# A change to a kernel

A Trainium2 kernel in raw Bass. Each change is traced through the code before it is run; then its result is given, and at the end why.

## The inputs

From the reference program:

~~~python
D_MODEL = 1024
BATCH = 1
SEQ = 256
DEPTH = 1
GRID_W = 64
CTX_LEN = 256
N_Q_HEADS = 8
N_KV_HEADS = 2
HEAD_DIM = 64
GROUP = N_Q_HEADS // N_KV_HEADS
ATTN_DIM = N_Q_HEADS * HEAD_DIM
KV_DIM = N_KV_HEADS * HEAD_DIM
CONV_DIM = D_MODEL - ATTN_DIM
MIX_DIM = ATTN_DIM + CONV_DIM
CONV_K = 3
OFF_K = ATTN_DIM
OFF_V = OFF_K + KV_DIM
OFF_B = OFF_V + KV_DIM
OFF_C = OFF_B + CONV_DIM
OFF_U = OFF_C + CONV_DIM
MIX_IN_DIM = OFF_U + CONV_DIM
D_FF = 2816
N_MOD = 9
ROPE_THETA = 10000.0
Q_BLOCK = 128
ATTN_SCALE = HEAD_DIM ** -0.5
EPS = 1e-6
A_GROUPS = 4
A_GROUP_DIM = 128
A_WIDTH = A_GROUPS * A_GROUP_DIM
CHUNK = 128
N_HEADS = 4
HEAD_DIM_2 = 128
B_WIDTH = N_HEADS * HEAD_DIM_2
KV_LATENT = 256
ROT_DIM = HEAD_DIM_2 // 4
IDX_HEADS = 4
IDX_DIM = 64
IDX_ROT = IDX_DIM // 4
TOPK_MAX = 256
ROPE_THETA_2 = 500000.0
N_BRANCHES = 2
PEER_HEADS = 8
PEER_KEY_DIM = 256
PEER_HALF = PEER_KEY_DIM // 2
N_KEYS = 128
N_EXPERTS = N_KEYS * N_KEYS
PEER_TOPK = 16
PEER_BLOCK = 128
def setup_inputs(seed=0):
    out = dict(first_inputs(seed))
    for name, value in second_inputs(seed + 1).items():
        if name != "x":
            out[name + "_2"] = value
    return out
def setup_inputs(seed=0):
    import zlib
    import numpy as np
    out = dict(_drawn_inputs(seed))
    spreads = {}
    factors = {'norm_ffn1': 3.909,
     'q_norm': 5.591,
     'k_norm': 5.942,
     'attn_out_norm': 3.184,
     'conv_out_norm': 3.26,
     'norm_ffn2': 3.898,
     'norm1_g_2': 2.845,
     'v_norm_g_2': 26.821,
     'v_norm_b_2': 25.757,
     'kv_norm_g_2': 8.0,
     'q_norm_g_2': 8.0,
     'k_norm_g_2': 8.0,
     'norm2_g_2': 37.784,
     'spatial_b_2': 3.754}
    for name, (base, spread) in spreads.items():
        noise = np.random.default_rng([zlib.crc32(name.encode()), seed]).standard_normal(out[name].shape)
        drawn = base * np.exp(spread * noise) if base else spread * noise
        out[name] = __import__('jax').numpy.asarray(drawn.astype(out[name].dtype))
    for name, factor in factors.items():
        out[name] = (out[name] * factor).astype(out[name].dtype)
    return out
~~~

## The kernel

This version passes the check below. Parts that the changes do not touch are left out, as marked.

~~~python
from contextlib import ExitStack
import numpy as np
import concourse.bass as bass
from concourse import mybir
F32 = mybir.dt.float32
U32 = mybir.dt.uint32
I32 = mybir.dt.int32
FR = mybir.dt.float32r
ALU = mybir.AluOpType
ACT = mybir.ActivationFunctionType
AX = mybir.AxisListType.X
EPS = 1e-6
BIG = 1e30
NS = 8
NSP = 4
AHEAD = 3
RAWS = 8
# ... lines 18 to 24 stand in the diff
KC = {}
KCN = 0
for _n, _w in [("ident", 128), ("pick", 2), ("ones", 128), ("perm2", 128), ("perm3", 128), ("both", 128), ("perm4", 128),
               ("cosn", 128), ("sinn", 128), ("gqk", 256), ("cap", 512), ("iota", 16), ("inv2", 1), ("inv3", 1)]:
    KC[_n] = (KCN, KCN + _w)
# ... lines 30 to 36 left out
class Tally:
    def __init__(self, sem, step=1):
        self.sem, self.step, self.n, self.value, self.counted = sem, step, 0, {}, False
    def to(self, *name):
        self.n += 1
        self.value[name] = self.n * self.step
        return self.sem, self.step
    def also(self, *name):
        self.value[name] = self.n * self.step
    def at(self, *name):
        return self.sem, self.value[name] if self.counted else self.value.get(name, self.step)
    def now(self):
        return self.sem, self.n * self.step
class Once:
    def __init__(self, e):
        self.e, self.met = e, {}
    def wait_ge(self, sem, value):
        if self.met.get(sem.name, 0) < value:
            self.met[sem.name] = value
            self.e.wait_ge(sem, value)
# ... lines 57 to 63 left out
        self.of = {}
        self.restart()
    def restart(self):
        self.turn, self.held, self.use, self.i = list(range(6)), set(), {}, 0
    def order(self, turn):
        self.turn, self.i = list(turn), 0
# ... lines 70 to 75 left out
        before, self.use[b], self.of[key] = self.use.get(b), key, b
# ... lines 77 to 92 left out
OPEN_DVE = [("root", 0), ("lo", 0), ("made", 0), ("scaled", 0), ("low", 0), ("made", 1), ("scaled", 1), ("lo", 1), ("low", 1)]
for _j in range(2, 8):
    OPEN_DVE += [("made", _j), ("scaled", _j)] + [("lo", _j)] * (_j < 4) + [("low", _j)]
# ... lines 96 to 103 left out
                + [(d, 256, 512) for d in range(JOINT, 8)])
    return [(d, 0, 512 if st_ == "f1" else 256) for d in range(8)]
def mix_order():
    out = [("proj", "q", c) for c in range(4)] + [("copy", "q"), ("proj", "kv", 0), ("rope", "q", 0), ("rope", "q", 1)]
    out += [("proj", "kv", 1), ("copy", "k"), ("turn", "q", 0), ("turn", "q", 1), ("sums",), ("rope", "k"), ("proj", "gc", 0),
# ... lines 109 to 124 stand in the diff
            out.append(fillers.pop(0))
# ... lines 126 to 133 stand in the diff
        0: [("unscaled", "ki", 0)],
        1: [("rope2", "qi", 0), ("rope2", "qi", 1), ("unscaled", "ck", 0)],
        2: [("rope2", "ki", 0), ("roped2", "qi", 0), ("unscaled", "ck", 1), ("csq",)],
        3: [("roped2", "ki", 0), ("roped2", "qi", 1), ("csum",)],
        4: [("ix", i, p) for p in range(2) for i in range(2)] + [("cnorm",)],
# ... lines 139 to 149 left out
        16: [("pt", 0), ("div", 1), ("soft", 2), ("pick", 1, 7)],
        17: [("pt", 1), ("div", 2), ("soft", 3), ("pick", 1, 8)],
# ... lines 152 to 182 left out
    at = {0: [("query", 4, 0, 128), ("query", 5, 0, 128)], 9: [("query", 6, 0, 128)], 10: [("query", 7, 0, 128)],
          11: [("norm", 1)], 12: [("turn_h", 1, 0), ("turn_h", 1, 1)]}
# ... lines 185 to 190 left out
    at = {}
    for hd, c in ((1, 0), (2, 5), (3, 13), (4, 22), (5, 28), (6, 34), (7, 40)):
# ... lines 193 to 195 left out
    for hd in range(2, 8):
        at.update({8 * (hd + 5) + p: ("route", 1, hd, p) for p in range(5)})
    return at
def peer_order(early, later):
# ... lines 200 to 234 left out
    for g in range(256):
        t, k = divmod(g, 128)
        at, n = min(free)
        free.remove((at, n))
        if g:
            free.append((g // 2 + 1, n))
        times, before = use.get(n, (0, None))
# ... lines 242 to 244 left out
def program(nc, T, out, dbg=None):
    ctx = ExitStack()
    with ctx:
        def sb(name, shape, dt=F32):
            return ctx.enter_context(nc.sbuf_tensor(name, shape, dt))
        def sem(name):
            return ctx.enter_context(nc.semaphore(name))
        mm, ac, dv, po = (Tally(sem(n)) for n in ("pe_group", "act_result", "dve_result", "pool_result"))
        s_hi, s_lo = sem("high_part"), sem("low_part")
        s_w = [sem(f"weights_in{i}") for i in range(NS)]
        s_a = [sem(f"ada_rows_in{i}") for i in range(3)]
# ... lines 256 to 262 stand in the diff
        ring = sb("ring", [128, NS, 1024])
        with ExitStack() as once:
            WR, HR, AR = (once.enter_context(nc.sbuf_tensor(n, [128, w], FR))
                          for n, w in (("WR", 8192), ("HR", 8192), ("AR", 11264)))
        WF, HF, AA = (sb(n, [128, w]) for n, w in (("WF", 8192), ("HF", 8192), ("AF", 11264)))
# ... lines 268 to 271 left out
        AB = sb("AB", [128, 6144])
# ... lines 273 to 285 left out
        def C(n):
            return cv[:, CV[n][0]:CV[n][1]]
        def K(n):
            return kc[:, KC[n][0]:KC[n][1]]
# ... lines 290 to 293 left out
        def R(a, b_):
            return Rf[:, 256 * a:256 * b_]
# ... lines 296 to 298 left out
        BA = C("b_ada")
        bc = AB[:, 4096:5632].rearrange("p (i c) -> p i c", i=3)
        wsp = AB[:, 5632:6144]
        posi = AB[:, 3328:3584].bitcast(I32)
# ... lines 303 to 307 left out
        kvN = AA[:, 1024:2048].rearrange("p (t c) -> p t c", t=4)
# ... lines 309 to 311 left out
        gb = AA[:, 4608:5632].rearrange("p (j t) -> p j t", j=4)
        pad = AA[:, 5632:5632 + 4 * 258]
        pz = pad.rearrange("p (j t) -> p j t", j=4)
        cs = AA[:, 6664:7688].rearrange("p (j t) -> p j t", j=4)
        Pb = AA[:, 7688:9736].rearrange("p (j s) -> p j s", j=4)
# ... lines 317 to 323 stand in the diff
        MX = [(MXR[:, 0, k, :], MXR[:, 1, k, :]) for k in range(8)]
        cvw = C("conv")
        raw = [AR[:, o:o + 2064].rearrange("p (k c) -> p k c", k=8) for o in (8960, 6656)]
        ft = AB[:, 0:2048].rearrange("p (k t) -> p k t", k=8)
        def act_view(st_, js):
# ... lines 329 to 396 left out
        W, TILES = [], {}
# ... lines 398 to 424 left out
                tile(T["mo" + s[1]][s[2]], 8, 128, "out", s[1], s[2])
# ... lines 426 to 472 left out
        def halves(m):
            _, nk, cols = W[m]
# ... lines 475 to 480 left out
        def bank_of(*key):
            return psum[banks.of.get(key, 0)]
# ... lines 483 to 493 left out
        items = [(n // 8, n % 8) for n in range(16)]
# ... lines 495 to 498 left out
        def tensor_program(e):
            q = Once(e)
            banks.restart()
            def bank(*key):
                b, before = banks.take(key)
                if before:
                    q.wait_ge(*emptied(before))
                return psum[b]
# ... lines 507 to 610 left out
            def ffn(st_, N, rounds):
                for rn, js in enumerate(rounds):
                    Ar = act_view(st_, js)
                    if st_ == "f2":
                        for ks in (range(0, 6), range(6, 8)):
                            for w in ("gate", "up"):
# ... lines 617 to 620 left out
                                for k in ks:
                                    q.wait_ge(*dv.at("mo", "raw", k))
# ... lines 623 to 650 left out
            for s in MIX:
# ... lines 652 to 679 left out
                elif s[0] == "turn":
                    o = bank(*s)
                    if s[1] == "q":
                        q.wait_ge(*dv.at("roped", "q", s[2]))
                        for j in range(4):
                            x = e.transpose(o[:, 128 * j:128 * j + 128], qN[:, s[2], 128 * j:128 * j + 128], K("ident"))
                    else:
                        q.wait_ge(*dv.at("roped", "k"))
                        for t_ in range(4):
                            x = e.transpose(o[:, 128 * t_:128 * t_ + 128], kvN[:, t_, 0:128], K("ident"))
                    x.then_inc(*mm.to(*s))
                elif s[0] == "front":
                    i, hd = items[s[1]]
                    a = slice(64 * (hd % 2), 64 * (hd % 2) + 64)
                    o = bank("s", s[1])
                    q.wait_ge(*ac.at("turn", "q", i))
                    q.wait_ge(*ac.at("turn", "k"))
                    e.matmul(o[:, :], qT[a, i, 128 * (hd // 2):128 * (hd // 2) + 128], kT[a, :],
                             start=True, stop=True).then_inc(*mm.to("s", s[1]))
                elif s[0] == "back":
                    o = bank("pt", s[1])
                    q.wait_ge(*ac.at("ps", "s", s[1]))
                    for k in range(4):
# ... lines 703 to 728 stand in the diff
                        bank("mo", c)
                        banks.held.add(banks.of["mo", c])
                    o = bank_of("mo", c)
                    m = last_tile(*s)
                    q.wait_ge(s_lo, m + 1)
                    wh, wl = halves(m)
                    for d in range(2):
                        for k in range(4):
                            if w == "c":
                                q.wait_ge(*dv.at("mx", k))
                            else:
                                q.wait_ge(*dv.at("mxa", 0))
                                q.wait_ge(*dv.at("mxa", 1))
# ... lines 742 to 744 left out
                    mm.also("out", w, c)
# ... lines 746 to 760 left out
            for s in SEC:
# ... lines 762 to 791 left out
                elif s[0] == "rope2":
# ... lines 793 to 795 left out
                    if w == "qi":
                        e.matmul(o[:, 0:256], K("perm3"), qi[:, j, :], start=True, stop=True).then_inc(*mm.to("rope", w, j))
# ... lines 798 to 971 left out
        def scalar_program(e):
            q = Once(e)
            done = [0]
            def hi(upto):
                while done[0] < min(upto + 1, NW):
                    m = done[0]
                    done[0] += 1
                    _, nk, cols = W[m]
# ... lines 980 to 985 left out
            def evac(dst, key, src):
                q.wait_ge(*mm.at(*key))
                e.copy(dst, src).then_inc(*ac.to("ps", *key))
                ac.also(*key)
            def root(key, r):
                q.wait_ge(*dv.at("recip", *key))
                e.activation(r, r, ACT.Sqrt).then_inc(*ac.to("root", *key))
# ... lines 993 to 1060 left out
            def squares(key, k, src, ready, first, via):
# ... lines 1062 to 1066 left out
                e.activation(first if k == 0 else via[0](k), src, ACT.Square).then_inc(*ac.to("sq", key, k))
            def mix_high(t_, k):
                a = slice(256 * t_, 256 * t_ + 256)
                q.wait_ge(*dv.at("mix", "f", k, t_))
                e.activation(Hp(k, a.start, a.stop)[0], F[:, k % 3, a], ACT.Identity,
                             bias=M[:, 24 + k, t_:t_ + 1]).then_inc(*ac.to("mix", "hi", k, t_))
            def squares_f1(d, a):
# ... lines 1074 to 1081 left out
                if d < 7:
                    q.wait_ge(*dv.at("f1", "x", d, a))
                    q.wait_ge(*(po.at("sq", "f1", JOINT - 1) if d == JOINT else po.at("sq", key, d - 1)))
                    e.activation(sq(2 + t_, 3 + t_), XT[:, d, a:a + 256], ACT.Square).then_inc(*ac.to("sq", key, d))
# ... lines 1086 to 1095 left out
            for s in MIX:
# ... lines 1097 to 1101 left out
                elif s[0] == "copy":
                    w, dst = ("q", qN) if s[1] == "q" else ("kv", kvN.rearrange("p (b t) c -> p b (t c)", b=2))
                    q.wait_ge(*mm.at(w, 3 if w == "q" else 1))
                    for b in range(2):
                        e.copy(dst[:, b, :], bank_of(w, b)[:, :]).then_inc(*ac.to("ps", w, b))
                    q.wait_ge(*ac.now())
                    if w == "q":
                        q.wait_ge(*dv.at("mix", "h", 7, 1))
                        for i in range(2):
                            e.activation(F[:, i, :], qN[:, i, :], ACT.Square).then_inc(*ac.to("sq", "q", i))
                    else:
                        e.activation(F[:, 2, :].rearrange("p (t c) -> p t c", t=4), kvN[:, :, 0:128], ACT.Square).then_inc(
# ... lines 1114 to 1116 left out
                elif s[0] == "turn":
                    evac(qT[:, s[2], :] if s[1] == "q" else kT, s, bank_of(*s)[:, :])
                elif s[0] == "front":
                    n = s[1]
                    if n >= 4:
                        q.wait_ge(*mm.at("pt", n - 4))
                    q.wait_ge(*dv.at("nm", n))
                    e.activation(Pb[:, n % 4, :], bank_of("s", n)[:, :], ACT.Exp, bias=hs[:, 72 + n:73 + n],
                                 scale=hs[:, 24 + n:25 + n], accum_out=hs[:, 88 + n:89 + n]).then_inc(*ac.to("ps", "s", n))
                elif s[0] == "back":
                    n = s[1]
                    if n >= 4:
                        q.wait_ge(*mm.at("pv", n - 4))
                    evac(PT[:, n % 4, :, :], ("pt", n), bank_of("pt", n)[:, :].rearrange("p (k q) -> p k q", k=4))
                elif s[0] == "csq":
                    j = s[1]
                    q.wait_ge(*dv.at("conv", j))
# ... lines 1134 to 1160 stand in the diff
                            q.wait_ge(*dv.at("mo", "x", d))
                            e.activation(raw[0][:, d, 0:256], XT[:, d, 0:256], ACT.Copy, scale=co[:, d, 0:1]).then_inc(
                                *ac.to("raw hi", d))
                        for d in (2 * s[2], 2 * s[2] + 1):
                            squares("mo", d, XT[:, d, 0:256], dv.at("mo", "x", d), sq(0, 1),
                                    (lambda k: sq(1 + (k - 1) % 3, 2 + (k - 1) % 3), 3, "mo"))
            hi_for("f2", "gate", 0)
            root(("mo",), R(2, 3))
            def squares_f2(d, a):
                q.wait_ge(*dv.at("f2", "x", d, 0))
                e.activation(raw2[d][0], XT[:, d, 0:256], ACT.Copy, scale=co[:, d, 1:2]).then_inc(*ac.to("raw2 hi", d))
# ... lines 1172 to 1175 left out
                for key, first, scale, o in (("f2", 0, 1.0, 0), ("f2g", 1, C("g_fin")[:, d:d + 1], 1)):
# ... lines 1177 to 1186 left out
            for k in range(8):
# ... lines 1188 to 1190 left out
                e.copy(H256[k][0], F[:, k % 3, 0:256]).then_inc(*ac.to("sec hi", k))
            for s in SEC:
                if s[0] == "proj":
# ... lines 1194 to 1198 left out
                    if w == "q2":
                        q.wait_ge(*mm.at(w, j))
                        e.activation(q2sq[:, j, :], o, ACT.Square).then_inc(*ac.to("sq", "q2", j))
                        e.activation(q2[:, j, :], o, ACT.Copy, scale=C("qn2")).then_inc(*ac.to("ps", "q2", j))
# ... lines 1203 to 1220 left out
                elif s[0] == "csq":
                    q.wait_ge(*dv.at("ck", 0))
                    e.activation(sq(0, 1), ck[:, 0, :], ACT.Square).then_inc(*ac.to("sq", "ck"))
# ... lines 1224 to 1227 left out
                elif s[0] == "kv":
                    q.wait_ge(*mm.at("k2", 0))
                    e.activation(sq(2, 3), bank_of("k2", 0)[:, 0:256], ACT.Square).then_inc(*ac.to("sq", "k2"))
                    e.activation(k2, bank_of("k2", 0)[:, 0:256], ACT.Copy, scale=C("kn2")).then_inc(*ac.to("ps", "k2", 0))
# ... lines 1232 to 1241 left out
                elif s[0] == "exp":
# ... lines 1243 to 1246 left out
                    e.activation(P_, P_, ACT.Exp, bias=small[:, c + 1:c + 2], scale=1.0,
                                 accum_out=small[:, c + 2:c + 3]).then_inc(*ac.to("exp2", n))
# ... lines 1249 to 1267 left out
            for s in PEER:
# ... lines 1269 to 1299 left out
                elif s[0] == "exp":
# ... lines 1301 to 1303 left out
                    e.activation(gate[:, t_, 16 * hd:16 * hd + 16], best[:, 8 * t_ + hd, :], ACT.Exp,
                                 bias=small[:, c:c + 1], scale=rt_[:, 0:1] if t_ == hd == 0 else 1.0,
                                 accum_out=small[:, c + 1:c + 2]).then_inc(*ac.to("gexp", t_, hd))
# ... lines 1307 to 1331 left out
        def vector_program(e):
            q = Once(e)
            done, ada, junked = [0], [16], []
            def lo(upto):
                while done[0] < min(upto + 1, NW):
                    m = done[0]
                    done[0] += 1
                    _, nk, cols = W[m]
# ... lines 1340 to 1371 left out
            def recip(key, r, N, inv, mul=None):
                q.wait_ge(*mm.at("rms", *key))
                src = bank_of("rms", *key)[:, 0:N]
                if mul is None:
                    e.tensor_scalar(r, src, inv, EPS, ALU.mult, ALU.add).then_inc(*dv.to("ps", "rms", *key))
                else:
                    q.wait_ge(*dv.now())
                    e.scalar_tensor_tensor(out=r, in0=src, scalar=inv, in1=mul, op0=ALU.mult, op1=ALU.mult).then_inc(
                        *dv.to("ps", "rms", *key))
                    q.wait_ge(*dv.now())
                    e.tensor_scalar(r, r, EPS, None, ALU.add).then_inc(*dv.to("eps", *key))
                q.wait_ge(*dv.now())
                e.reciprocal(r, r).then_inc(*dv.to("recip", *key))
# ... lines 1385 to 1392 left out
                e.tensor_copy(dst[0], src).then_inc(*dv.to(*name, "hi"))
                q.wait_ge(*dv.now())
                e.tensor_tensor(dst[1], src, dst[0].bitcast(F32), ALU.subtract).then_inc(*dv.to(*name))
            def low_shifted(key, k, f, ns, sh):
                for s in range(ns):
                    a = slice(256 * s, 256 * s + 256)
                    hi, low = Hp(k, a.start, a.stop)
# ... lines 1400 to 1417 left out
                e.tensor_tensor(S(2 * i), S(2 * i), S(2 * i + 1), ALU.add).then_inc(*dv.to("sq", "x", i))
# ... lines 1419 to 1470 left out
                                e.tensor_tensor(g_, g_, og[:, 0:256], ALU.add).then_inc(*dv.to("ps", st_, "gate", j))
                                dv.also("shift", "gate", j)
                                q.wait_ge(*ac.at("low part", "up", j))
                                e.tensor_tensor(u_, u_, ou[:, 0:256], ALU.add).then_inc(*dv.to("ps", st_, "up", j))
# ... lines 1475 to 1482 left out
                            e.tensor_copy(raw_shift(j, 0), og[:, 256:257]).then_inc(*dv.to("ps", st_, "gate", j))
# ... lines 1484 to 1486 left out
                            e.tensor_copy(raw_shift(j, 1), ou[:, 256:257]).then_inc(*dv.to("ps", st_, "up", j))
# ... lines 1488 to 1544 left out
                e.tensor_scalar(r, bank_of("rms", "f1", t_)[:, 0:256], 1.0 / 1024, EPS, ALU.mult, ALU.add).then_inc(
                    *dv.to("ps", "rms", "f1", t_))
# ... lines 1547 to 1555 left out
            def mix_low(t_, k):
                a = slice(256 * t_, 256 * t_ + 256)
                hi, low = Hp(k, a.start, a.stop)
# ... lines 1559 to 1593 left out
                e.tensor_tensor(tmp, src, sin, ALU.mult).then_inc(*dv.to("ps", "rope", *key))
# ... lines 1595 to 1627 left out
            for s in MIX:
# ... lines 1629 to 1644 left out
                elif s[0] == "sums":
                    for i in range(2):
                        e.reduce_sum(hs[:, 8 * i:8 * i + 8], F[:, i, :].rearrange("p (h d) -> p h d", h=8), AX).then_inc(
                            *dv.to("sums", i))
                    q.wait_ge(*ac.at("sq", "k"))
                    e.reduce_sum(hs[:, 16:24], F[:, 2, :].rearrange("p (h d) -> p h d", h=8), AX).then_inc(*dv.to("sums", 2))
                    q.wait_ge(*dv.now())
                    e.tensor_scalar(hs[:, 0:24], hs[:, 0:24], 1.0 / 64, EPS, ALU.mult, ALU.add).then_inc(*dv.to("sums", 3))
                    q.wait_ge(*dv.now())
                    e.reciprocal(hs[:, 0:24], hs[:, 0:24]).then_inc(*dv.to("recip", "heads"))
                elif s[0] == "rope":
                    kx = kvN[:, :, 0:128].rearrange("p t (h d) -> p t h d", h=2)
                    q.wait_ge(*ac.at("root", "heads"))
# ... lines 1658 to 1661 left out
                    e.tensor_scalar(hs[:, 24:40], hs[:, 0:16], 0.125, None, ALU.mult).then_inc(*dv.to("scales"))
                    e.tensor_scalar(hs[:, 40:56], hs[:, 0:16], -0.125, None, ALU.mult).then_inc(*dv.to("scales"))
                    q.wait_ge(*dv.at("k scaled", 3))
                    for t_ in (2, 3):
                        e.tensor_tensor(kx[:, t_, :, :], kx[:, t_, :, :],
                                        gqk[:, 2, :].unsqueeze(1).broadcast_to([128, 2, 64]), ALU.mult).then_inc(
# ... lines 1668 to 1670 left out
                elif s[0] == "front":
                    n = s[1]
                    q.wait_ge(*mm.at("s", n))
                    e.reduce_max(hs[:, 56 + n:57 + n], bank_of("s", n)[:, :], AX).then_inc(*dv.to("max", n))
                    q.wait_ge(*dv.now())
                    e.tensor_tensor(hs[:, 72 + n:73 + n], hs[:, 56 + n:57 + n], hs[:, 40 + n:41 + n], ALU.mult).then_inc(
                        *dv.to("nm", n))
                elif s[0] == "conv":
# ... lines 1679 to 1683 left out
                    elif part == 1:
                        for i in (1, 2):
                            q.wait_ge(*dv.at("conv", j, i - 1))
                            e.scalar_tensor_tensor(out=cs[:, j, :], in0=pz[:, j, i:i + 256],
                                                   scalar=cvw[:, 3 * j + i:3 * j + i + 1], in1=cs[:, j, :], op0=ALU.mult,
                                                   op1=ALU.add).then_inc(*dv.to("conv", j, i))
                    else:
                        q.wait_ge(*dv.at("conv", j, 2))
                        q.wait_ge(*ac.at("gb", j))
                        e.tensor_tensor(cs[:, j, :], cs[:, j, :], gb[:, j, :], ALU.mult).then_inc(*dv.to("conv", j))
                elif s[0] == "cn" and s[1] == 0:
                    last_square("c", cs[:, 3, :], sq(3, 4), dv.at("conv", 3))
                elif s[0] == "cn" and s[1] == 1:
                    recip(("c",), R(0, 1), 256, 1.0 / 512)
                elif s[0] == "cn":
                    k = s[2]
                    q.wait_ge(*ac.at("root", "c"))
                    if k < 4:
                        if k == 3:
                            q.wait_ge(*dv.at("mx", 0))
                        e.scalar_tensor_tensor(out=F[:, k % 3, 0:256], in0=cs[:, k, :], scalar=C("con")[:, k:k + 1],
                                               in1=R(0, 1), op0=ALU.mult, op1=ALU.mult).then_inc(*dv.to("mixf", k))
                    if k:
                        q.wait_ge(*ac.at("mx hi", k - 1))
                        e.tensor_tensor(MX[k - 1][1], F[:, (k - 1) % 3, 0:256], MX[k - 1][0].bitcast(F32),
# ... lines 1709 to 1740 stand in the diff
                        c = s[2]
                        if c == 0:
                            q.wait_ge(*ac.at("shift hi"))
                            e.tensor_tensor(raw[1][:, :, 256:258], M[:, 48:56, 0:1].broadcast_to([128, 8, 2]),
                                            raw[0][:, :, 256:258].bitcast(F32), ALU.subtract).then_inc(*dv.to("shift lo"))
                        q.wait_ge(*mm.at("out", "a", c))
                        for d in (2 * c, 2 * c + 1):
                            e.scalar_tensor_tensor(out=XT[:, d, 0:256], in0=bank_of("mo", c)[:, 256 * (d % 2):256 * (d % 2) + 256],
                                                   scalar=M[:, 40 + d, 0:1], in1=XT[:, d, 0:256], op0=ALU.mult,
                                                   op1=ALU.add).then_inc(*dv.to("ps", "mo", c))
                            dv.also("mo", "x", d)
# ... lines 1752 to 1758 left out
            q.wait_ge(*po.at("sq", "mo", 4))
# ... lines 1760 to 1762 left out
            q.wait_ge(*ac.at("root", "mo"))
            def angles(p):
                o = 2 - 2 * (p // 2)
                inv = ("inv3", "inv2")[p // 2]
                sn, cn, nn = rt[:, o, :], rt[:, o + 1, :], rt[:, 4, :]
# ... lines 1768 to 1770 left out
                if p % 2 == 0:
                    q.wait_ge(*dv.now())
                    e.tensor_scalar(ang, posf, K(inv), None, ALU.mult).then_inc(*dv.to("ang"))
# ... lines 1774 to 1776 left out
                    e.tensor_scalar(nn, nn, MAGIC, None, ALU.subtract).then_inc(*dv.to("ang"))
# ... lines 1778 to 1781 left out
                else:
                    q.wait_ge(*dv.at("ang"))
                    e.tensor_scalar(cn, ang, np.pi / 2, None, ALU.add).then_inc(*dv.to("cn"))
                    q.wait_ge(*dv.now())
                    e.tensor_scalar(nn, cn, PI_, TWO_PI, ALU.is_gt, ALU.mult).then_inc(*dv.to("cn"))
                    q.wait_ge(*dv.now())
                    e.tensor_tensor(cn, cn, nn, ALU.subtract).then_inc(*dv.to("cn"))
                    q.wait_ge(*dv.now())
                    e.tensor_scalar(cn, cn, -PI_, PI_, ALU.max, ALU.min).then_inc(*dv.to("cn"))
# ... lines 1791 to 1804 left out
            q.wait_ge(*mm.at("rms", "f2"))
            e.tensor_scalar(ra, bank_of("rms", "f2")[:, 0:256], 1.0 / 1024, EPS, ALU.mult, ALU.add).then_inc(
                *dv.to("ps", "rms", "f2"))
            q.wait_ge(*mm.at("rms", "f2g"))
            q.wait_ge(*dv.now())
            e.tensor_scalar(rc, ra, EPS, None, ALU.mult).then_inc(*dv.to("eps", "f2g"))
            q.wait_ge(*dv.now())
            e.scalar_tensor_tensor(out=rc, in0=bank_of("rms", "f2g")[:, 0:256], scalar=1.0 / 1024, in1=rc, op0=ALU.mult,
                                   op1=ALU.add).then_inc(*dv.to("ps", "rms", "f2g"))
            q.wait_ge(*dv.now())
            e.reciprocal(rc, rc).then_inc(*dv.to("recip", "f2g"))
# ... lines 1816 to 1890 left out
            for s in SEC:
# ... lines 1892 to 1906 left out
                    e.tensor_tensor(ki, o[:, 0:256], rt[:, 3, :], ALU.mult).then_inc(*dv.to("ps", "rope", w, j))
# ... lines 1908 to 1948 left out
                    e.tensor_scalar(rq, bank_of("rms", "q2")[:, 0:8], 128 * EPS, None, ALU.add).then_inc(
                        *dv.to("ps", "rms", "q2"))
# ... lines 1951 to 1998 left out
                elif s[0] == "za":
                    c = s[1]
                    hi, low = (Hs[:, n, 0:4, 256 + 128 * c:384 + 128 * c] for n in range(2))
# ... lines 2002 to 2122 left out
        def pool_program(e):
# ... lines 2124 to 2128 left out
                    e.tensor_tensor(dst, dst, via(k), ALU.add).then_inc(*po.to("sq", key, k))
# ... lines 2130 to 2142 left out
                    e.tensor_tensor(sq(t_, t_ + 1), sq(t_, t_ + 1), sq(2 + t_, 3 + t_), ALU.add).then_inc(*po.to("sq", key, k))
# ... lines 2144 to 2155 left out
            for k in range(8):
# ... lines 2157 to 2159 left out
                e.tensor_tensor(ft[:, k, :], ft[:, k, :], R(2, 3), ALU.mult).then_inc(*po.to("f2", "f", k))
# ... lines 2161 to 2164 left out
                    e.tensor_tensor(sq(o, o + 1), sq(o, o + 1), sq(2 + o, 3 + o), ALU.add).then_inc(*po.to("sq", key, k))
            q.wait_ge(*mm.at("f2", "out", 0, 7, 0))
            e.dma_start(wuk.rearrange("p k c -> p (k c)"), T["wuk"][0]).then_inc(s_uk, 16)
            e.dma_start(wuv.rearrange("p k c -> p (k c)"), T["wuv"][0]).then_inc(s_uk, 16)
# ... lines 2169 to 2183 left out
            for k in range(8):
                q.wait_ge(*ac.at("root", "f2"))
                e.tensor_scalar(xs[k], xs[k], C("g_fin")[:, k:k + 1], None, ALU.mult).then_inc(*po.to("x gained", k))
                q.wait_ge(*po.now())
                e.tensor_tensor(xs[k], xs[k], R(3, 4), ALU.mult).then_inc(*po.to("x1", k))
# ... lines 2189 to 2215 left out
        def sync_program(e):
            q = Once(e)
            e.dma_start(cv[:, :], T["cvec"]).then_inc(s_c, 16)
            e.dma_start(kc[:, 0:KC["ones"][1]], T["kcst"][:, 0:KC["ones"][1]]).then_inc(s_c, 16)
            r = 0
            for n in BEGIN:
                if n == "x":
                    for k in range(0, 8, 2):
                        e.dma_start(XT[:, k:k + 2, :], T["xT"][:, k:k + 2, :]).then_inc(s_x[k // 2], 16)
                    continue
                if n == "c":
                    for i, name in enumerate(("c", "cctx")):
                        e.dma_start(sbc[:, i, :], T[name].partition_broadcast(128)).then_inc(s_sb, 16)
                    continue
                for which in range(1 if isinstance(n, str) else 2):
                    if r >= NS:
                        q.wait_ge(*start_used(r - NS))
                    src = W[LOADS[r][1]][0] if isinstance(n, str) else T["w_ada"][8 * (1 - which) + n]
                    e.dma_start(ring[:, r % NS, :], src).then_inc(s_w[r % NS], 16)
                    r += 1
            first_mo = TILES["gb", 0][0][0]
            for m in range(4, NW):
                src, nk, cols = W[m]
                r = NA + m
                if m == 6:
                    e.dma_start(kc[:, KC["ones"][1]:KCN], T["kcst"][:, KC["ones"][1]:KCN]).then_inc(s_c3, 16)
                if m == first_mo:
# ... lines 2243 to 2249 stand in the diff
                    q.wait_ge(*start_used(r - NS))
                else:
                    q.wait_ge(s_lo, m - NS + 1)
                e.dma_start(ring[:, r % NS, 0:nk * cols], src).then_inc(s_w[r % NS], 16)
            for i in range(24, SLOTS):
                e.dma_start(raw_at(i), T[RAW[i][0]][RAW[i][1]]).then_inc(s_raw[i], 16)
            for i, (w, n) in enumerate(RAW):
# ... lines 2257 to 2267 left out
                e.dma_start(raw_at(i), T[w][n]).then_inc(s_raw[s_], 16)
                if i == 15:
                    q.wait_ge(*dv.at("ps", "wa", 3))
                    e.dma_start(skw, T["sk"]).then_inc(s_k, 16)
            for t_ in range(2):
                for h in range(2):
                    q.wait_ge(*dv.at("y", t_, h))
                    a = slice(512 * h, 512 * h + 512)
                    e.dma_start(out[128 * t_:128 * t_ + 128, a], hN[:, t_, a]).then_inc(s_out, 16)
            q.wait_ge(s_out, 64)
# ... lines 2278 to 2347 left out
def pairs(w):
    return np.ascontiguousarray(w.reshape(4, 128, 4, 2, 128).transpose(2, 1, 3, 0, 4).reshape(4, 128, 1024))
def layout(i):
    def cols(v):
        v = np.asarray(v)
        return v.reshape(-1, 128).T
    mi, w2 = i["w_mix_in"][0], i["w_in_2"][0]
    heads = np.concatenate([np.arange(64) + 64 * (j + 4 * half) for j in range(4) for half in range(2)])
    mo = i["w_mix_out"][0]
# ... lines 2357 to 2362 left out
    c2 = np.stack([cols(i["c"][0]), cols(i["c_ctx"])], 2).reshape(128, 16)
    cw = i["conv_w"][0].reshape(3, 4, 128).transpose(2, 1, 0).reshape(128, 12)
    vec = {
        "c2": c2, "b_ada": cols(i["b_ada"][0]), "g_ffn1": cols(i["norm_ffn1"][0]),
# ... lines 2367 to 2372 stand in the diff
    xc = np.concatenate([i["x"][0], i["ctx"][0]], 0).T.reshape(8, 128, 512).transpose(1, 0, 2)
    sk = i["peer_subkeys_2"][0].reshape(16, 128, 128).transpose(2, 0, 1)
    return {
        "cvec": cvec, "kcst": kcst, "xT": xc,
        "vg": i["v_norm_g_2"][0], "vb": i["v_norm_b_2"][0], "bs": i["spatial_b_2"][0].reshape(512),
        "wsp": i["spatial_w_2"][0].transpose(2, 0, 1).reshape(128, 512),
        "pos": i["positions_2"][0],
# ... lines 2380 to 2386 stand in the diff
        "wa": pairs(i["w_a_out_2"][0]), "wb": pairs(i["w_b_out_2"][0]), "wo": tiles(i["w_o_2"][0]),
        "wq": tiles(i["peer_wq_2"][0]),
        "sk": sk.reshape(128, 8, 2, 128),
        "puv": np.concatenate([i["peer_u_2"][0], i["peer_v_2"][0]], 1),
    }
DBG = {}
def kernel(**inputs):
    import concourse.bacc as _bacc
    from concourse.bass_utils import run_bass_kernel_spmd as _run
    lay = layout({k: np.asarray(v) for k, v in inputs.items()})
    nc = _bacc.Bacc("TRN2", target_bir_lowering=False, num_devices=1, dynamic_dma_scratch_size=4096)
    arrays, T = {}, {}
    for name, a in lay.items():
        a = np.ascontiguousarray(a)
        arrays[f"in_{name}"] = a
        T[name] = nc.dram_tensor(f"in_{name}", a.shape, mybir.dt.from_np(a.dtype), kind="ExternalInput").ap()
# ... lines 2403 to 2407 left out
~~~

## The check

Each version is built for the chip and then run in the instruction-level simulator with its race detector on. The run must end, and the outputs must be finite and agree with the reference within bounds. A version can fail by a data race, a semaphore race, a deadlock, NaN or inf, wrong values, a read of memory that it has not written, or a refusal by the build. The simulator fills memory that was never written with NaN and refuses most reads of bytes that still belong to an earlier tile. The race detector takes semaphore waits and drains, with what follows from them, as order. Queue order serves between TensorE's matmuls and transposes, except in the row-tile case below; on another engine it does not order a compute instruction's write after an earlier compute instruction's read, whatever the distance. It also counts as data races, when nothing orders them, two engines on one PSUM bank and 32-partition quadrant, reads included; two matmuls from different row tiles of one tiling mode into one bank and quadrant; and two Pool instructions in which different Q7 cores both read or both write the same 16 partitions, the cores being counted from each operand's start partition. A wait on an engine's compute instruction covers its earlier compute instructions. Most reads of SBUF or PSUM bytes last written under another tensor's name are refused, padding included.

## Change 1, to the kernel above

~~~diff
--- before.py
+++ after.py
@@ -18,7 +18,7 @@
 CV = {}
 CVN = 0
 for _n, _w in [("c2", 16), ("b_ada", 72), ("g_ffn1", 8), ("g_mix", 8), ("g_ffn2", 8), ("g_fin", 8),
-               ("g_n1", 8), ("g_n2", 8), ("conv", 12), ("con", 4),
+               ("g_n1", 8), ("g_n2", 8), ("conv", 12), ("con", 4), ("aon", 4),
                ("kvn", 2), ("qn2", 1), ("kn2", 1)]:
     CV[_n] = (CVN, CVN + _w)
     CVN += _w
@@ -109,16 +109,14 @@
             ("proj", "cu", 0), ("proj", "gb", 0), ("turn", "k")]
     fillers = [("proj", w, j) for j in range(1, 4) for w in ("gc", "cu", "gb")]
     due = [("conv", 0, p) for p in range(3)]
-    norms = {4: [("csq", 0)], 7: [("csq", 1)], 9: [("conv", 3, p) for p in range(3)] + [("csq", 2), ("cn", 0)], 11: [("cn", 1)],
-             12: [("an", 0, 0)], 13: [("an", 0, 1)], 15: [("roots",)], 16: [("cn", 2, 0)], 17: [("cn", 2, 1), ("cn", 2, 2)],
-             18: [("cn", 2, 3)], 19: [("cn", 2, 4), ("an", 0, 2)]}
-    for n in range(20):
+    norms = {4: [("csq", 0)], 7: [("csq", 1)]}
+    for n in range(8):
         if n < 16 and n % 2 == 0:
             out += [("front", n), ("front", n + 1)]
         if 2 <= n < 18:
             out.append(("back", n - 2))
-        if n >= 4:
-            out.append(("pv", n - 4))
+        if n >= 4 and n % 2:
+            out.append(("pv", (n - 5) // 2))
         if due:
             out.append(due.pop(0))
         if fillers:
@@ -126,8 +124,14 @@
             if out[-1][1] == "gb" and out[-1][2] < 3:
                 due += [("conv", out[-1][2], p) for p in range(3)]
         out += norms.get(n, [])
-    out += [("an", 1, 0), ("an", 1, 1), ("an", 1, 2), ("out", "c", 0), ("an", 0, 3), ("out", "c", 1), ("an", 1, 3),
-            ("out", "c", 2), ("out", "c", 3)]
+    out += [("front", 8), ("front", 9), ("back", 6), ("conv", 2, 2), ("an", 0, 0), ("proj", "gb", 3), ("back", 7),
+            ("front", 10), ("front", 11), ("pv", 2), ("conv", 3, 0), ("conv", 3, 1), ("conv", 3, 2), ("csq", 2), ("cn", 0),
+            ("an", 0, 1), ("back", 8), ("back", 9), ("front", 12), ("front", 13), ("pv", 3), ("an", 0, 2), ("cn", 1),
+            ("back", 10), ("back", 11), ("front", 14), ("front", 15), ("an", 0, 3), ("pv", 4), ("back", 12), ("back", 13),
+            ("pv", 5), ("an", 0, 4), ("an", 1, 0), ("roots",), ("back", 14), ("back", 15), ("pv", 6), ("an", 1, 1),
+            ("cn", 2, 0), ("cn", 2, 1), ("cn", 2, 2), ("cn", 2, 3), ("pv", 7), ("cn", 2, 4), ("an", 0, 5)]
+    out += [("an", 1, 2), ("an", 1, 3), ("out", "c", 0), ("an", 0, 6), ("an", 1, 4), ("out", "c", 1), ("an", 1, 5),
+            ("out", "c", 2), ("an", 1, 6), ("out", "c", 3)]
     return out + [("out", "a", c) for c in range(4)]
 def second_order():
     ahead = {
@@ -256,7 +260,7 @@
         s_c, s_c2, s_c3, s_sb = (sem(n) for n in ("vectors_in", "gating_consts_in", "consts_in", "c_rows_in"))
         s_x = [sem(f"x_in{i}") for i in range(4)]
         s_raw = [sem(f"whole_weights_in{i}") for i in range(SLOTS)]
-        s_uk, s_k, s_out, s_aon = sem("wuk_wuv_in"), sem("subkeys_in"), sem("out_stored"), sem("attn_out_gain_in")
+        s_uk, s_k, s_out = sem("wuk_wuv_in"), sem("subkeys_in"), sem("out_stored")
         tallies = (mm, ac, dv, po)
         banks = Banks()
         psum = [ctx.enter_context(nc.psum_tensor(f"ps{i}", [128, 512], F32)) for i in range(8)]
@@ -317,7 +321,7 @@
         aN = AA[:, 9736:10760].rearrange("p (i c) -> p i c", i=2)
         PT = AB[:, 0:2048].rearrange("p (s k q) -> p s k q", s=4, k=4)
         cq, sq_, ck_, sk_ = (AB[:, 2048 + 128 * n:2176 + 128 * n].rearrange("p (i d) -> p i d", i=2) for n in range(4))
-        aon = AB[:, 2560:3072]
+        ra_ = AB[:, 2560:2816].rearrange("p (i q) -> p i q", i=2)
         gqk = K("gqk").rearrange("p (n d) -> p n d", n=4)
         hs = sb("hs", [128, 128])
         MXR = AR[:, 0:4096].rearrange("p (h k t) -> p h k t", h=2, k=8)
@@ -703,26 +707,35 @@
                         x = e.transpose(o[:, 128 * k:128 * k + 128], Pb[:, s[1] % 4, 128 * k:128 * k + 128], K("ident"))
                     x.then_inc(*mm.to("pt", s[1]))
                 elif s[0] == "pv":
-                    i, hd = items[s[1]]
-                    if hd == 0:
+                    i, j = divmod(s[1], 4)
+                    if j == 0:
                         bank("o", i)
                         banks.held.add(banks.of["o", i])
-                    o = bank_of("o", i)[:, 64 * hd:64 * hd + 64]
-                    q.wait_ge(*ac.at("pt", s[1]))
+                    o = bank_of("o", i)[:, 128 * j:128 * j + 128]
+                    q.wait_ge(*ac.at("pt", 2 * s[1] + 1))
                     for k in range(4):
-                        x = e.matmul(o, PT[:, s[1] % 4, k, :], kvN[:, k, 128 + 64 * (hd % 2):192 + 64 * (hd % 2)],
-                                     start=k == 0, stop=k == 3)
-                    x.then_inc(*mm.to("pv", s[1]))
+                        for g in range(2):
+                            x = e.matmul(o[64 * g:64 * g + 64, :], kvN[:, k, 128 + 64 * g:192 + 64 * g],
+                                         PT[:, (2 * s[1] + g) % 4, k, :], start=k == 0, stop=k == 3)
+                            if k == 3:
+                                x.then_inc(*mm.to("pv", 2 * s[1] + g))
+                    mm.also("pv", 2 * s[1])
                 elif s[0] == "cn" and s[1] == 1:
                     total(("rms", "c"), 256, "ones", sq(0, 1), po.at("sq", "c", 2), sq(3, 4), dv.at("sqlast", "c"))
-                elif s[0] == "an" and s[2] == 0:
-                    banks.held.discard(banks.of["o", s[1]])
-                elif s[0] == "an" and s[2] == 3:
-                    o = bank("turn", "a", s[1])
-                    q.wait_ge(*dv.at("an", s[1]))
+                elif s[0] == "an" and s[2] == 1:
+                    o = bank("over", s[1])
+                    q.wait_ge(*ac.at("spread sums", s[1]))
                     for j in range(4):
                         x = e.transpose(o[:, 128 * j:128 * j + 128], aN[:, s[1], 128 * j:128 * j + 128], K("ident"))
-                    x.then_inc(*mm.to("turn", "a", s[1]))
+                    x.then_inc(*mm.to("over", s[1]))
+                elif s[0] == "an" and s[2] == 2:
+                    banks.held.discard(banks.of["o", s[1]])
+                elif s[0] == "an" and s[2] == 4:
+                    o = bank("rms", "a", s[1])[:, 0:128]
+                    q.wait_ge(*ac.at("sq", "a", s[1]))
+                    for j in range(4):
+                        x = e.matmul(o, K("ones"), R(2, 4)[:, 128 * j:128 * j + 128], start=j == 0, stop=j == 3)
+                    x.then_inc(*mm.to("rms", "a", s[1]))
                 elif s[0] == "out":
                     _, w, c = s
                     if w == "c":
@@ -1134,27 +1147,34 @@
                     e.activation(sq(j, j + 1), cs[:, j, :], ACT.Square).then_inc(*ac.to("sq", "c", j))
                 elif s[0] == "roots":
                     root(("c",), R(0, 1))
-                    root(("a", 0), hs[:, 122:123])
+                    root(("a", 0), ra_[:, 0, :])
                 elif s[0] == "cn" and s[1] == 2 and s[2] < 4:
                     k = s[2]
                     q.wait_ge(*dv.at("mixf", k))
                     e.copy(MX[k][0], F[:, k % 3, 0:256]).then_inc(*ac.to("mx hi", k))
-                elif s[0] == "an" and s[2] == 0:
-                    i = s[1]
-                    q.wait_ge(*dv.at("ps", "o", i))
-                    e.activation(R(2, 4), aN[:, i, :], ACT.Square, accum_out=hs[:, 120 + i:121 + i]).then_inc(
-                        *ac.to("sq", "a", i))
-                elif s[0] == "an" and s[1:] == (1, 1):
-                    root(("a", 1), hs[:, 123:124])
-                elif s[0] == "an" and s[2] == 3:
-                    i = s[1]
-                    q.wait_ge(*mm.at("turn", "a", i))
-                    e.copy(MXR[:, 0, 4:8, 128 * i:128 * i + 128],
-                           bank_of("turn", "a", i)[:, :].rearrange("p (j q) -> p j q", j=4)).then_inc(*ac.to("mxa hi", i))
+                elif s[0] == "an":
+                    _, i, p = s
+                    if p == 0:
+                        q.wait_ge(*dv.at("over sums", i))
+                        e.copy(aN[:, i, :].rearrange("p (h d) -> p h d", h=8),
+                               hs[:, 104 + 8 * i:112 + 8 * i].unsqueeze(2).broadcast_to([128, 8, 64])).then_inc(
+                                   *ac.to("spread sums", i))
+                    elif p == 1:
+                        evac(R(2, 4), ("over", i), bank_of("over", i)[:, :])
+                    elif p == 3:
+                        q.wait_ge(*dv.at("ps", "o", i))
+                        e.activation(R(2, 4), aN[:, i, :], ACT.Square).then_inc(*ac.to("sq", "a", i))
+                    elif p == 5 and i:
+                        root(("a", 1), ra_[:, 1, :])
+                    elif p == 6:
+                        q.wait_ge(*dv.at("an", i))
+                        e.copy(MXR[:, 0, 4:8, 128 * i:128 * i + 128], aN[:, i, :].rearrange("p (j q) -> p j q", j=4)).then_inc(
+                            *ac.to("mxa hi", i))
                 elif s[0] == "out":
                     hi_for(*s)
                     if s[1:] == ("a", 0):
                         q.wait_ge(*dv.at("f2", "co"))
+                        q.wait_ge(*dv.at("mxa", 1))
                         e.copy(raw[0][:, :, 256:258], M[:, 48:56, 0:1].broadcast_to([128, 8, 2])).then_inc(*ac.to("shift hi"))
                     if s[1] == "a":
                         for d in (2 * s[2], 2 * s[2] + 1):
@@ -1709,32 +1729,26 @@
                                         ALU.subtract).then_inc(*dv.to("mx", k - 1))
                 elif s[0] == "an":
                     _, i, p = s
-                    ri, ra_ = hs[:, 104 + 8 * i:112 + 8 * i], hs[:, 122 + i:123 + i]
                     if p == 0:
                         q.wait_ge(*ac.at("ps", "s", 8 * i + 7))
-                        e.reciprocal(ri, hs[:, 88 + 8 * i:96 + 8 * i]).then_inc(*dv.to("rsum", i))
-                        q.wait_ge(*dv.now())
+                        e.reciprocal(hs[:, 104 + 8 * i:112 + 8 * i], hs[:, 88 + 8 * i:96 + 8 * i]).then_inc(*dv.to("over sums", i))
+                    elif p == 2:
                         q.wait_ge(*mm.at("pv", 8 * i + 7))
-                        e.tensor_tensor(aN[:, i, :].rearrange("p (h d) -> p h d", h=8),
-                                        bank_of("o", i)[:, :].rearrange("p (h d) -> p h d", h=8),
-                                        ri.unsqueeze(2).broadcast_to([128, 8, 64]), ALU.mult).then_inc(*dv.to("ps", "o", i))
-                    elif p == 1:
-                        q.wait_ge(*ac.at("sq", "a", i))
-                        e.tensor_scalar(ra_, hs[:, 120 + i:121 + i], 1.0 / 512, EPS, ALU.mult, ALU.add).then_inc(
-                            *dv.to("eps", "a", i))
-                        q.wait_ge(*dv.now())
-                        e.reciprocal(ra_, ra_).then_inc(*dv.to("recip", "a", i))
-                    elif p == 2:
+                        q.wait_ge(*ac.at("over", i))
+                        e.tensor_tensor(aN[:, i, :], bank_of("o", i)[:, :], R(2, 4), ALU.mult).then_inc(*dv.to("ps", "o", i))
+                    elif p == 4:
+                        recip(("a", i), ra_[:, i, :], 128, 1.0 / 512)
+                    elif p == 5:
                         q.wait_ge(*ac.at("root", "a", i))
-                        q.wait_ge(s_aon, 16)
-                        e.scalar_tensor_tensor(out=aN[:, i, :], in0=aN[:, i, :], scalar=ra_, in1=aon, op0=ALU.mult,
-                                               op1=ALU.mult).then_inc(*dv.to("an", i))
-                    else:
+                        for j in range(4):
+                            a = aN[:, i, 128 * j:128 * j + 128]
+                            e.scalar_tensor_tensor(out=a, in0=a, scalar=C("aon")[:, j:j + 1], in1=ra_[:, i, :], op0=ALU.mult,
+                                                   op1=ALU.mult).then_inc(*dv.to("an", i))
+                    elif p == 6:
                         hi, low = (MXR[:, n, 4:8, 128 * i:128 * i + 128] for n in range(2))
                         q.wait_ge(*ac.at("mxa hi", i))
-                        e.tensor_tensor(low, bank_of("turn", "a", i)[:, :].rearrange("p (j q) -> p j q", j=4),
-                                        hi.bitcast(F32), ALU.subtract).then_inc(*dv.to("ps", "turn", "a", i))
-                        dv.also("mxa", i)
+                        e.tensor_tensor(low, aN[:, i, :].rearrange("p (j q) -> p j q", j=4), hi.bitcast(F32),
+                                        ALU.subtract).then_inc(*dv.to("mxa", i))
                 elif s[0] == "out" and s[1] == "c":
                     lo_for(*s)
                 elif s[0] == "out":
@@ -2243,7 +2257,6 @@
                     q.wait_ge(*dv.at("M", 8))
                     for i, n in enumerate(("vg", "vb", "bs")):
                         e.dma_start(bc[:, i, :], T[n].partition_broadcast(128)).then_inc(s_c2, 16)
-                    e.dma_start(aon, T["aon"].partition_broadcast(128)).then_inc(s_aon, 16)
                     e.dma_start(wsp, T["wsp"]).then_inc(s_c2, 16)
                     e.dma_start(posi, T["pos"].partition_broadcast(128)).then_inc(s_c2, 16)
                 if r - NS < len(LOADS):
@@ -2367,6 +2380,7 @@
         "g_mix": cols(i["norm_mix"][0]), "g_ffn2": cols(i["norm_ffn2"][0]), "g_fin": cols(i["final_norm"]),
         "g_n1": cols(i["norm1_g_2"][0]), "g_n2": cols(i["norm2_g_2"][0]),
         "conv": cw, "con": cols(i["conv_out_norm"][0]),
+        "aon": cols(i["attn_out_norm"][0][heads]),
         "kvn": cols(i["kv_norm_g_2"][0]), "qn2": cols(i["q_norm_g_2"][0]), "kn2": cols(i["k_norm_g_2"][0]),
     }
     cvec = np.concatenate([vec[n] for n in CV], 1)
@@ -2380,7 +2394,7 @@
         "w_ada": tiles(i["w_ada"][0][:, :2048]),
         "w_adaT": i["w_ada"][0].T.reshape(72, 128, 1024), "c": i["c"][0], "cctx": i["c_ctx"], "f1i": tiles(i["w_ffn1_in"][0]), "f1o": tiles(i["w_ffn1_out"][0]),
         "miq": wide(mi[:, heads], 512), "mikv": wide(mi[:, 512:768], 256), "mi": tiles(mi[:, 768:]),
-        "moc": pairs(mo[512:]), "moa": pairs(mo[:512][heads]), "aon": i["attn_out_norm"][0][heads],
+        "moc": pairs(mo[512:]), "moa": pairs(mo[:512][heads]),
         "f2i": tiles(i["w_ffn2_in"][0]), "f2o": tiles(i["w_ffn2_out"][0]),
         "w2": tiles(w2r), "w2v": wide(w2[:, 512:1024], 512),
         "wuk": tiles(i["w_uk_2"][0]), "wuv": tiles(i["w_uv_2"][0]),
~~~

### Trace

1. The hunks, in order.
- CV gains `("aon", 4)` columns in the vector constants.
- `mix_order`: the loop shrinks to `range(8)`, one `pv` per head pair, and an explicit tail follows.
- `s_aon` is dropped.
- `aon` in AB becomes `ra_` at AB[2560:2816].
- Tensor: `pv` writes transposed output in two 64-partition halves; new `over` transposes; a `rms a` ones-matmul.
- Scalar: spread, evacuation, square, root and hi copy; one added wait before `raw[0]`.
- Vector: reciprocal, multiply, recip, gain and low part.
- The `aon` DMA is removed; the layout moves the gain into `cvec`.

2. Does the tail still hold every step? `fillers` has nine entries; eight trips pop eight, leaving `("proj", "gb", 3)`, which the tail lists. The `due` list yields conv 0 at n=0..2 and conv 1 at n=3..5 (gb 1 comes at n=2). Gb 2 at n=5 adds conv 2, whose parts 0 and 1 go at n=6 and 7. The tail starts with conv 2 part 2, then conv 3. Fronts 0..7 and backs 0..5 are in the loop, and 8..15 and 6..15 in the tail. Pairs 0 and 1 of `pv` fall at n=5 and 7, and 2..7 follow. Nothing is missing or doubled.

3. Can the PT and Pb rings of four jam? Scalar back n waits `mm.at("pv", n - 4)`. Back 4 (n=6) needs pair 0 (n=5); back 6 needs pair 1 (n=7); back 8 needs pair 2, listed before it; back 10 needs pair 3; back 12 needs pair 4; back 14 needs pair 5. All come earlier. Pair 7 waits `ac.at("pt", 15)`, and back 15 is earlier. Exp n waits `pt` n-4: front 8 needs back 4, front 12 needs back 8, front 14 needs back 10, all earlier. No cycle here.

4. Is the new PV right? For pair s, i,j = divmod(s,4). The lhsT is `kvN[:, k, 128+64g:192+64g]`, [128,64]; the rhs is PT slot (2s+g)%4, [128 keys,128 queries]. The output is [64,128] at partitions 64g, columns 128j. Pair 5 gives i=1, j=1, slots 2 and 3, heads 2 and 3, with KV head hd%2 = g. Row 64g+d of chunk j is feature 128j+64g+d, the layout the old transposes made.

5. Do the interleaved `start` flags wipe each other? Two groups are open in one bank, g=0 on quadrants 0-1 and g=1 on 2-3. The Trainium skill's PSUM page states that `first_mm` clears the bank only on the quadrants written, bits and not data. The groups are independent, and finished columns of smaller j keep their data. Both halves use all 128 rows, so they are column tiles of one row tile. Closed.

6. Normalising. `hs[:, 104+8i:112+8i]` gets 1/sum after `ac.at("ps","s",8i+7)`. Scalar spreads it over aN as [query, 64h+d]; the transposes turn chunk j into [feature, query], evacuated to `R(2,4)`. Vector multiplies bank `o` by that, after waiting `pv` 8i+7 and `over` i. Shapes are all [128,512], with one PSUM input. The square then goes to `R(2,4)`, and four ones-matmuls accumulate [128,128], the sum over 512 features for each query. `recip` uses 1/512 and root follows. Values agree with the old norm.

7. Are `R(2,4)` reuses ordered? Square i waits `dv ps o i`, which follows the vector read. Evacuation 1 overwrites what `rms a 0` matmuls read; it waits `mm over 1`, issued after them, and a wait covers earlier ones on that engine. Square 1 again waits the vector read. Whether `sq` shares bytes with Rf lies in lines left out; no printed line shows it.

8. In-place aN. The multiply overwrites what `over` transposes read: `ac.at("over", i)` follows their `mm`. Gain writes overwrite what Square read: the root wait chains through recip, `mm rms a`, `ac sq a`. The same chain covers vector's own earlier write, which its queue order would not. The p 6 copy waits the last of four `an` increments.

9. MXR lies on AR[0:4096], and kvN on AA[1024:2048]. AR and AA are placed over the same bytes, since `once` closes before AF is allocated. `MXR[:, 0, 4:8]` is 1024:2048, exactly kvN. Does hi copy (0,6) overwrite V before the last `pv` finishes? Its printed wait is `dv.at("an", 0)`, and `("an",0,5)` itself waits for no late `pv`. Scalar, however, runs `("an",1,3)` earlier in its order and there waits `dv.at("ps","o",1)`, after `mm.at("pv", 15)`. That orders all V reads first.

10. The conv parts write AR[0:1024] and AR[2048:3072] at `cn 2`, before pair 7; neither range meets kvN. Vector has waited `mm s 15` by then, so all score matmuls have read their operands.

11. `raw[0]` is AR[8960:11024], over aN (9736:10760) and the end of Pb. The vector low part reads aN late, at p 6 of i=1. The added `q.wait_ge(*dv.at("mxa", 1))` stands before the first write, and every later scalar write follows it. `raw[1]` at 6656:8720 is first written after `ac shift hi`, so behind the same wait.

12. Banks. `("over", i)` is emptied by `evac`'s `ps over i`, and `("rms","a",i)` by `recip`'s `ps rms a i`; each happens in its own step. Bank `o` is held until p 2, after the pairs that fill it. At `out c` four of six become held with `o` 1 already discarded, leaving two for `rms a 1`. Rotation waits always point to earlier steps.

13. Roots: `("roots",)` comes after `an 0 4` and `cn 1`, so both recips are earlier. Root a 1 sits at (1,5) after (1,4). `out a` needs `mxa` 0 and 1, both earlier.

14. Constants: `cols` of 512 permuted gains gives [128,4], in CV order. `C("aon")[:, j:j+1]` matches chunk j. `ra_` fills 256 of the columns `aon` held, and vector writes them before root reads.

15. Weighing: no fault was followed to a failure. The riskiest access is the hi copy over V, closed by scalar's earlier wait on `ps o 1`; next is `raw[0]` over aN, closed by the added wait. The unseen `sq` and bank code leaves some doubt. A pass is forecast.

Verdict before the run: it passes the check (chance of passing: 84 in 100).

### Result

The version passed the check.

## Why change 1 passed

A near version failed with a data race:

~~~text
RaceCondition: Single-core race (core 0)
WRITE(AR) without proper synchronization with prior op READ(AF) which is DVE instruction #591, but this WRITE is only synchronized with DVE instructions through #589.
Prior Instruction I-7935 : DVE TensorTensor wait:S[act_result]>=157 out=[dt.float32r@AR_set+3200:[[11264, 128], [256, 4], [1, 128]]] in=[dt.float32@AF_set+10248:[[11264, 128], [1, 512]], dt.float32@AR_set+1152:[[11264, 128], [256, 4], [1, 128]]] op=AluOpType.subtract  update:S[dve_result]++1
Current Instruction I-10891 : ACT TensorCopy out=[dt.float32r@AR_set+9216:[[11264, 128], [258, 8], [1, 2]]] in=[dt.float32@M_set+96:[[144, 128], [2, 8], [0, 2]]]  update:S[act_result]++1
~~~

From that version to this one:

~~~diff
--- before.py
+++ after.py
@@ -1175,4 +1175,5 @@
                     if s[1:] == ("a", 0):
                         q.wait_ge(*dv.at("f2", "co"))
+                        q.wait_ge(*dv.at("mxa", 1))
                         e.copy(raw[0][:, :, 256:258], M[:, 48:56, 0:1].broadcast_to([128, 8, 2])).then_inc(*ac.to("shift hi"))
                     if s[1] == "a":
~~~

The place most easily broken is the reuse of `aN`. After the change the low part of the second query block reads `aN[:, i, :]` at `an` part 6; before, it read `bank_of("turn", "a", i)`, so no late vector read of `aN` stood in the way of `raw[0]`.

`aN[:, 1, :]` is AF 10248 to 10760. `raw[0]` starts at AR 8960, so its columns 256:258 start at 9216 and repeat every 258. Rows 4 and 5 begin at 10248 and 10506, inside that read.

The near version's message names this pair: the subtract reads `AF_set+10248` and writes `AR_set+3200`, which is `MXR[:, 1, 4:8, 128:256]`; the ACT copy writes `AR_set+9216`. The copy was ordered only through DVE #589, and the subtract is #591. The wait on `dv.at("f2", "co")` therefore did not cover it.

The one line that differs, `q.wait_ge(*dv.at("mxa", 1))`, waits for the increment of that very subtract. The deciding rule comes from the check as stated and the message: a write over bytes another engine reads needs a semaphore order after the read. The Trainium skill likewise says engines are independent and synchronise only through semaphores. The near version on a chip is not run.

The trace in hindsight. Step 11 decided it: it found `raw[0]` over `aN` and the added wait that orders the late vector read. Step 12 is false in "four of six become held with `o` 1 already discarded, leaving two for `rms a 1`": `("an", 1, 4)` stands after `("out", "c", 0)` and before `("out", "c", 1)`, so only `mo` 0 is held when that bank is taken. The six is wrong too, since `banks.order(range(8))` stands before the loop over `MIX`; the other recounted numbers hold. Step 7 left `sq` open and step 12 relied on left-out bank code; the pass settles both for the checker. Step 10 is false in "before pair 7" for one write: `("cn", 2, 4)`, which writes `MX[3][1]` at AR 2816 to 3072, stands after `("pv", 7)`; that range still does not meet `kvN`, so the conclusion stands. Step 10 also does not treat AR 3072 to 4096, written by the low part; the pass settles it likewise.

To carry over. When a change makes a late step read an SBUF buffer in place of a PSUM bank, find the next writer of those bytes under any overlapping name, and check that its wait covers that new last reader.
